# A change to a kernel

A Trainium2 kernel in Tile. Each change is traced through the code before it is run; then its result is given, and at the end why.

## The inputs

From the reference program:

~~~python
D_MODEL = 1024
BATCH = 1
SEQ = 2048
DEPTH = 1
DEC_BATCH = 8
DEC_SEQ = 16
PAST_LEN = 512
CHUNK = 64
Q_BLOCK = 128
EPS = 1e-6
D_SSD = 512
SSD_HEAD_DIM = 64
N_SSD_HEADS = D_SSD // SSD_HEAD_DIM
N_SSD_GROUPS = 2
SSD_HEADS_PER_GROUP = N_SSD_HEADS // N_SSD_GROUPS
D_STATE = 128
SSD_CONV_W = 4
SSD_CONV_DIM = D_SSD + 2 * N_SSD_GROUPS * D_STATE
D_FOX = 512
FOX_HEAD_DIM = 64
N_FOX_HEADS = D_FOX // FOX_HEAD_DIM
FOX_SCALE = FOX_HEAD_DIM ** -0.5
D_MIX = D_SSD + D_FOX
IN_COLS = D_SSD + SSD_CONV_DIM + N_SSD_HEADS + 3 * D_FOX + N_FOX_HEADS
D_FF = 2816
FFN_CONV_W = 3
kernel_name = 'hymba_ssd_fox_convffn_stream_step'
_drawn_inputs = setup_inputs
def setup_inputs(seed: int = 0) -> dict:
    key = jax.random.key(seed)
    ks = jax.random.split(key, 24)
    f32 = jnp.float32
    nrm = lambda k, shape, s=1.0: jax.random.normal(k, shape, f32) * s
    dt0 = jnp.exp(jax.random.uniform(ks[12], (DEPTH, N_SSD_HEADS), f32) * (math.log(0.1) - math.log(0.001)) + math.log(0.001))
    return {
        'x_prompt': nrm(ks[0], (BATCH, SEQ, D_MODEL)),
        'x_sample': nrm(ks[1], (DEC_BATCH, DEC_SEQ, D_MODEL)),
        'cache_fox_k': nrm(ks[2], (DEPTH, DEC_BATCH, PAST_LEN, N_FOX_HEADS, FOX_HEAD_DIM)),
        'cache_fox_v': nrm(ks[3], (DEPTH, DEC_BATCH, PAST_LEN, N_FOX_HEADS, FOX_HEAD_DIM)),
        'cache_fox_logf': jax.nn.log_sigmoid(nrm(ks[4], (DEPTH, DEC_BATCH, PAST_LEN, N_FOX_HEADS)) + 3.0),
        'state_ssd': nrm(ks[5], (DEPTH, DEC_BATCH, N_SSD_HEADS, SSD_HEAD_DIM, D_STATE), 0.5),
        'state_ssd_conv': nrm(ks[6], (DEPTH, DEC_BATCH, SSD_CONV_W - 1, SSD_CONV_DIM)),
        'state_ffn_conv': nrm(ks[7], (DEPTH, DEC_BATCH, FFN_CONV_W - 1, 2 * D_FF)),
        'norm1_g': 1.0 + nrm(ks[8], (DEPTH, D_MODEL), 0.02),
        'w_in': nrm(ks[9], (DEPTH, D_MODEL, IN_COLS), D_MODEL ** -0.5),
        'ssd_conv_w': nrm(ks[10], (DEPTH, SSD_CONV_W, SSD_CONV_DIM), SSD_CONV_W ** -0.5),
        'ssd_conv_b': nrm(ks[11], (DEPTH, SSD_CONV_DIM), 0.02),
        'ssd_dt_bias': dt0 + jnp.log(-jnp.expm1(-dt0)),
        'ssd_a_log': jnp.log(jax.random.uniform(ks[13], (DEPTH, N_SSD_HEADS), f32, 1.0, 16.0)),
        'ssd_d': 1.0 + nrm(ks[14], (DEPTH, N_SSD_HEADS), 0.1),
        'ssd_norm_g': 1.0 + nrm(ks[15], (DEPTH, D_SSD), 0.02),
        'fox_f_bias': jax.random.uniform(ks[16], (DEPTH, N_FOX_HEADS), f32, 1.0, 5.0),
        'w_out': nrm(ks[17], (DEPTH, D_MIX, D_MODEL), D_MIX ** -0.5),
        'norm2_g': 1.0 + nrm(ks[18], (DEPTH, D_MODEL), 0.02),
        'w_up': nrm(ks[19], (DEPTH, D_MODEL, 2 * D_FF), D_MODEL ** -0.5),
        'ffn_conv_w': nrm(ks[20], (DEPTH, FFN_CONV_W, 2 * D_FF), FFN_CONV_W ** -0.5),
        'ffn_conv_b': nrm(ks[21], (DEPTH, 2 * D_FF), 0.02),
        'w_down': nrm(ks[22], (DEPTH, D_FF, D_MODEL), D_FF ** -0.5),
        'final_norm_g': 1.0 + nrm(ks[23], (D_MODEL,), 0.02),
    }
def setup_inputs(seed=0):
    import zlib
    import numpy as np
    out = dict(_drawn_inputs(seed))
    spreads = {}
    factors = {'cache_fox_logf': 8.203,
     'ssd_norm_g': 3.718,
     'norm2_g': 2.874,
     'ffn_conv_b': 4.457,
     'final_norm_g': 8.437}
    for name, (base, spread) in spreads.items():
        noise = np.random.default_rng([zlib.crc32(name.encode()), seed]).standard_normal(out[name].shape)
        drawn = base * np.exp(spread * noise) if base else spread * noise
        out[name] = __import__('jax').numpy.asarray(drawn.astype(out[name].dtype))
    for name, factor in factors.items():
        out[name] = (out[name] * factor).astype(out[name].dtype)
    return out
~~~

## The kernel

This version passes the check below. Parts that the changes do not touch are left out, as marked.

~~~python
from contextlib import ExitStack
import concourse.bass as bass
import concourse.tile as tile
from concourse import mybir
from concourse.masks import make_identity
from concourse._compat import with_exitstack
F32 = mybir.dt.float32
F32R = mybir.dt.float32r
BF16 = mybir.dt.bfloat16
AF = mybir.ActivationFunctionType
ALU = mybir.AluOpType
AX = mybir.AxisListType
PSUM = bass.MemoryType.PSUM
DRAM = bass.MemoryType.DRAM
P = 128
D = 1024
KT = D // P
SEQ = 2048
NB = 8
NT = 16
PAST = 512
TOK = SEQ + NB * NT
NTILE = TOK // P
SMP = NTILE - 1
H = 8
HD = 64
FF = 2816
NFF = FF // P
EPS = 1e-6
NEG = -1.0e30
C_Z, C_X, C_DT, C_Q, C_K, C_V, C_F = 0, 512, 1536, 1544, 2056, 2568, 3080
PAD1 = 4
PAD2 = 2
NPART = 4
FPARTS = [
    [(0, 384, False), (384, 768, False)],
    [(768, 1152, False), (1152, 1536, False)],
    [(1536, 1920, False), (1920, 2048, True)],
]
GRP = 2
KB = 4
DQ = "sass"
YB = 9
WB = 6
XB = 1
QB = 4
PB = 5
WA = 3
LEAD = 4
def win_width(w, pad):
    return pad + (w[1] - w[0]) + (P if w[2] else 0)
def win_tiles(w):
    return [c for c in range(w[0] // P, w[1] // P)] + ([SMP] if w[2] else [])
@with_exitstack
def hybrid_step(ctx: ExitStack, tc: tile.TileContext, i: dict, o: dict):
    nc = tc.nc
    V, S, G, T = nc.vector, nc.scalar, nc.gpsimd, nc.tensor
    dma, dW, dS, dA = ({"s": nc.sync, "a": nc.scalar, "g": nc.gpsimd}[x].dma_start for x in DQ)
    ctx.enter_context(nc.allow_non_contiguous_dma(reason="small layout moves"))
    dram = ctx.enter_context(tc.tile_pool(name="dram", bufs=1, space=DRAM))
    q1_d = dram.tile([H, 2, HD, SEQ], F32, name="q1_d")
    q2_d = dram.tile([H, 68, SEQ], F32, name="q2_d")
    k1_d = dram.tile([H, 2, HD, SEQ], F32, name="k1_d")
    k2_d = dram.tile([H, 68, SEQ], F32, name="k2_d")
    qs_d = dram.tile([4, P, P], F32, name="qs_d")
    z_d = dram.tile([NTILE, P, 512], F32, name="z_d")
    xb_d = dram.tile([NTILE, P, 8, P], F32, name="xb_d")
    mix_d = dram.tile([NTILE, P, KT, P], F32, name="mix_d")
    h_d = dram.tile([NTILE, P, D], F32, name="h_d")
    ac_d = dram.tile([NTILE, H, P], F32, name="ac_d")
    sf_d = dram.tile([2, NB, H, PAST], F32, name="sf_d")
    kT_d = o["p_fox_kT"]
    const = ctx.enter_context(tc.tile_pool(name="const", bufs=1))
    ident = const.tile([P, P], F32, name="ident")
    make_identity(nc, ident)
    mhalf = const.tile([P, 4], F32, name="mhalf")
    V.memset(mhalf, -0.5)
    B = ExitStack()
    cb = B.enter_context(tc.tile_pool(name="cb", bufs=1, side="right"))
    ones = cb.tile([P, P], F32, name="ones")
    V.memset(ones, 1.0)
    g1c = cb.tile([P, KT], F32, name="g1c")
    nc.scalar.dma_start(g1c, i["g1c"])
    def split(src, hi, lo, heng, leng):
        if heng is S:
            S.copy(hi, src)
        else:
            heng.tensor_copy(hi, src)
        leng.tensor_sub(lo, src, hi.bitcast(F32))
    def split2(src, hi, lo, leng):
        S.copy(hi, src)
        m = src.shape[1] // 2
        for c in (slice(0, m), slice(m, 2 * m)):
            leng.tensor_sub(lo[:, c], src[:, c], hi[:, c].bitcast(F32))
    def rsq(ss, n):
        G.tensor_scalar(ss, ss, 1.0 / n, EPS, op0=ALU.mult, op1=ALU.add)
        G.tensor_tensor(ss, ss, mhalf[:, 0:ss.shape[1]], op=ALU.pow)
    def mm3(ps, whi, wlo, wt, W, n):
        for k in range(n):
            T.matmul(ps[:, :W], whi(k), wt[:, 0, k, :W], start=k == 0, stop=False)
            T.matmul(ps[:, :W], whi(k), wt[:, 1, k, :W], start=False, stop=False)
            T.matmul(ps[:, :W], wlo(k), wt[:, 0, k, :W], start=False, stop=k == n - 1)
    def h3(ap):
        return ap.rearrange("p (h d) -> p h d", h=8)
    def b8(ap):
        return ap.unsqueeze(2).to_broadcast([P, 8, 64])
    A = ExitStack()
    bp = B.enter_context(tc.tile_pool(name="b", bufs=1, side="right"))
    psb = B.enter_context(tc.tile_pool(name="psb", bufs=1, space=PSUM, side="right"))
    ap_ = A.enter_context(tc.tile_pool(name="a", bufs=1, reuse_waits="tile"))
    psa = A.enter_context(tc.tile_pool(name="psa", bufs=1, space=PSUM, reuse_waits="tile"))
    def at(shape, tag, bufs, dt=F32):
        return ap_.tile(shape, dt, tag=tag, name=tag, bufs=bufs)
    def mmt():
        return psa.tile([P, 512], F32, tag="mm", name="mm", bufs=3)
    def tpt():
        return psa.tile([P, 512], F32, tag="mm", name="tp", bufs=3)
    def bt_(shape, tag, bufs, dt=F32):
        return bp.tile(shape, dt, tag=tag, name=tag, bufs=bufs)
    def pss():
        return psb.tile([P, 512], F32, tag="s", name="s", bufs=4)
    wins_of = {}
    def part_windows(p):
        t0 = p * 512
        return [(t0, t0 + 256, False), (t0 + 256, t0 + 512, p == 0)]
    def a_head(p):
        first = p == 0
        prev = wins_of[p - 1][-1] if p else None
        wins_of[p] = []
        todo = []
        for e, w in enumerate(part_windows(p)):
            todo.append((e, w, w[0] // P, 2, PAD1, i["xTw"][w[0] // 256]))
            if w[2]:
                todo.append((e, w, SMP, 1, PAD1 + w[1] - w[0], i["xTs"]))
        def load(e, w, c0, n, col, xsrc):
            xTs = []
            for kk in range(0, KT, 4):
                xT = at([P, 4, 256], "qk" if first and e and n == 2 else "xT", 2)
                dma(xT[:, :, :n * P], xsrc[:, kk:kk + 4])
                xTs.append(xT)
            return xTs
        def sizes_by_columns(n, xTs):
            sq = at([P, 2, 4, 256], "cmw", WA)
            for kk in range(2):
                S.activation(sq[:, kk, :, :n * P], xTs[kk][:, :, :n * P], AF.Square)
            pz = tpt()
            for c in range(n):
                for k in range(KT):
                    T.matmul(pz[:, c:c + 1], sq[:, k // 4, k % 4, c * P:(c + 1) * P], ones[:, 0:1], start=k == 0, stop=k == KT - 1)
            ss = at([P, 2], "ss", 4)
            V.tensor_scalar(ss[:, 0:n], pz[:, 0:n], 1.0 / D, EPS, op0=ALU.mult, op1=ALU.add)
            G.tensor_tensor(ss[:, 0:n], ss[:, 0:n], mhalf[:, 0:n], op=ALU.pow)
            return [ss[:, c:c + 1] for c in range(n)]
        def sizes(c):
            ss = at([P, 2], "ss", 4)
            for hf in range(2):
                xt = at([P, 512], "xt", XB)
                dA(xt, i["xr"][c][:, hf * 512:(hf + 1) * 512])
                S.activation(xt, xt, AF.Square, accum_out=ss[:, hf:hf + 1])
            V.tensor_add(ss[:, 0:1], ss[:, 0:1], ss[:, 1:2])
            rsq(ss[:, 0:1], D)
            return ss[:, 0:1]
        def diagonals(ss):
            dgs = []
            for x in ss:
                dg = at([P, P], "dg", 2)
                S.activation(dg, ident, AF.Identity, scale=x)
                dgs.append(dg)
            return dgs
        def rows(e, w, c0, n, col, xsrc, xTs, dgs):
            N = n * P
            if col == PAD1:
                W = win_width(w, PAD1)
                wt = at([P, 2, KT, W], f"nT{e}", 1, F32R)
                if not e and first:
                    V.memset(wt[:, :, :, 0:PAD1].bitcast(F32), 0.0)
                else:
                    pw, pt = wins_of[p][0] if e else prev
                    ed = PAD1 + pw[1] - pw[0]
                    V.tensor_copy(wt[:, :, :, 0:PAD1], pt[:, :, :, ed - PAD1:ed].bitcast(F32))
                wins_of[p].append((w, wt))
            wt = wins_of[p][e][1]
            pr = tpt()
            for c in range(n):
                T.matmul(pr[:, c * P:(c + 1) * P], ones, dgs[c], start=True, stop=True)
            for kk in range(0, KT, 4):
                xT = xTs[kk // 4]
                for k in range(4):
                    V.scalar_tensor_tensor(xT[:, k, :N], xT[:, k, :N], g1c[:, kk + k:kk + k + 1], pr[:, :N],
                                           op0=ALU.mult, op1=ALU.mult)
                split(xT[:, :, :N], wt[:, 0, kk:kk + 4, col:col + N], wt[:, 1, kk:kk + 4, col:col + N], S,
                      V if kk else G)
                if not kk:
                    yield
        if first:
            for t in todo:
                xTs = load(*t)
                dgs = diagonals(sizes_by_columns(t[3], xTs))
                yield
                for _ in rows(*t, xTs, dgs):
                    pass
                yield
            return
        xTs = load(*todo[0])
        ss = [sizes(todo[0][2] + c) for c in range(4)]
        yield
        dgs = diagonals(ss[0:2])
        yield
        yield from rows(*todo[0], xTs, dgs)
        xTs = load(*todo[1])
        dgs = diagonals(ss[2:4])
        yield
        yield from rows(*todo[1], xTs, dgs)
        yield
    def gates(p, dtf):
        n = 5 if p == 0 else 4
        cs = [SMP] if p == 0 else []
        t = at([P, 5, 16], "g_t", 1)
        u = at([P, 5, 16], "g_u", 1)
        s = at([P, 5, 16], "g_s", 1)
# ... lines 221 to 227 left out
        V.tensor_scalar_add(s, u, 2.0)
        V.reciprocal(s, s)
        V.tensor_mul(s, s, u)
        V.tensor_mul(z, s, s)
        V.tensor_scalar_mul(ac, z, 1.0 / 17)
        for m in (15, 13, 11, 9, 7, 5, 3):
            V.scalar_tensor_tensor(ac, ac, 1.0 / m, z, op0=ALU.add, op1=ALU.mult)
        V.scalar_tensor_tensor(ac, ac, 1.0, s, op0=ALU.add, op1=ALU.mult)
        V.tensor_scalar_max(t, t, 0.0)
        V.scalar_tensor_tensor(t, ac, 2.0, t, op0=ALU.mult, op1=ALU.add)
        ld = at([P, 5, 16], "g_ld", 1)[:, :n]
        V.tensor_mul(ld[:, :, 0:8], t[:, :, 0:8], abc[:, None, :].to_broadcast([P, n, 8]))
# ... lines 240 to 246 left out
        pc = tpt()
        T.matmul(pc[:, 0:64], tri, ld[:, 0:4].rearrange("p c x -> p (c x)"), start=True, stop=True)
        T.matmul(pc[:, 128:192], ones, ld[:, 0:4].rearrange("p c x -> p (c x)"), start=True, stop=True)
        if p == 0:
            T.matmul(pc[:, 64:80], btri, ld[:, 4], start=True, stop=True)
            T.matmul(pc[:, 192:208], blk2, ld[:, 4], start=True, stop=True)
        ct = at([P, 2, 5, 16], "g_ct", 1)[:, :, :n]
        V.tensor_copy(ct, pc[:, 0:256].rearrange("p (a c x) -> p a c x", a=2, x=16)[:, :, :n])
        tp_ = at([P, 5, 8], "g_tp", 1)[:, :n]
        V.tensor_sub(tp_, ct[:, 1, :, 0:8], ct[:, 0, :, 0:8])
        regs = [(slice(0, 4), slice(4 * p, 4 * p + 4))] + ([(slice(4, 5), slice(SMP, SMP + 1))] if p == 0 else [])
        for a, b in regs:
            V.tensor_copy(dt_t[:, b], t[:, a, 0:8])
# ... lines 260 to 265 left out
        V.tensor_copy(an[:, 0:8 * n].rearrange("p (c h) -> p c h", h=8), ct[:, 0, :, 0:8])
        pr = tpt()
        T.transpose(pr[0:8 * n, 0:P], an[:, 0:8 * n], ident)
        ar = at([40, P], "g_ar", 1)
        V.tensor_copy(ar[0:8 * n], pr[0:8 * n, 0:P])
        dS(ac_d[4 * p:4 * p + 4].rearrange("c h p -> (c h) p"), ar[0:32])
        if p == 0:
            dS(ac_d[SMP], ar[32:40])
        nf = at([P, 4, 8], "g_nf", 1)
        for c in range(4):
            V.scalar_tensor_tensor(nf[:, c], ct[:, 0, c, 8:16], -1.0, car, op0=ALU.mult, op1=ALU.subtract)
            V.tensor_add(car, car, ct[:, 1, c, 8:16])
        nh = at([P, 2, 32], "g_nh", 1, F32R)
        split(nf.rearrange("p c h -> p (c h)"), nh[:, 0], nh[:, 1], V, V)
        yield
        for a in range(2):
            pr = tpt()
            for c in range(4):
                T.transpose(pr[0:8, c * P:(c + 1) * P], nh[:, a, c * 8:(c + 1) * 8].bitcast(F32), ident)
            fr = at([8, 512], "g_2k", 1)
            V.tensor_copy(fr, pr[0:8])
            dS(k2_d[:, 64 + a, p * 512:(p + 1) * 512], fr)
        yield
# ... lines 289 to 292 left out
        pd = tpt()
        T.matmul(pd[:, 0:64], ones, dm.rearrange("p b h -> p (b h)"), start=True, stop=True)
        S.activation(decs.rearrange("p b h -> p (b h)"), pd[:, 0:64], AF.Exp)
        clf = at([P, 512], "xT", 2)
        dma(clf[:, 0:256], i["clf"])
        pc = tpt()
        T.matmul(pc[:, 0:256], tri, clf[:, 0:256], start=True, stop=True)
        T.matmul(pc[:, 256:512], ones, clf[:, 0:256], start=True, stop=True)
        lcs = pc[:, 0:256].rearrange("p (b c h) -> p b c h", c=4, h=8)
        ltt = pc[:, 256:512].rearrange("p (b c h) -> p b c h", c=4, h=8)
# ... lines 303 to 305 left out
        for c in range(4):
            V.scalar_tensor_tensor(snf[:, :, :, c], lcs[:, :, c, :], -1.0, cto, op0=ALU.mult, op1=ALU.subtract)
            V.tensor_add(cto, cto, ltt[:, :, c, :])
        snh = at([P, 2, 256], "g_2k", 1, F32R)
        split(snf.rearrange("p b h c -> p (b h c)"), snh[:, 0], snh[:, 1], V, V)
        yield
        pr = tpt()
        for a in range(4):
            T.transpose(pr[:, a * P:(a + 1) * P], snh[:, a // 2, (a % 2) * P:(a % 2 + 1) * P].bitcast(F32), ident)
        snr = at([P, 512], "xT", 2)
        V.tensor_copy(snr, pr)
        for a in range(4):
            dS(sf_d[a // 2, 4 * (a % 2):4 * (a % 2) + 4].rearrange("b h (c p) -> (b h c) p", p=P), snr[:, a * P:(a + 1) * P])
        ow8 = at([P, 8, NB], "g_ow8", 1)
        V.tensor_mul(ow8, cto.rearrange("p b h -> p h b"), blkb[:, None, :].to_broadcast([P, 8, NB]))
        ow = at([P, 8], "g_ow", 1)
        V.tensor_reduce(ow, ow8, op=ALU.add, axis=AX.X)
        V.scalar_tensor_tensor(ow, ct[:, 0, 4, 8:16], -1.0, ow, op0=ALU.mult, op1=ALU.subtract)
        owh = at([P, 2, 8], "g_owh", 1, F32R)
        split(ow, owh[:, 0], owh[:, 1], V, V)
        yield
        pr = tpt()
        for a in range(2):
            T.transpose(pr[0:8, a * P:(a + 1) * P], owh[:, a].bitcast(F32), ident)
        V.tensor_copy(nfs, pr[0:8, 0:256].rearrange("p (a t) -> p a t", a=2))
    def a_body(p):
        wins = wins_of[p]
        def proj_tm(src, n, use):
            wm = []
# ... lines 335 to 354 left out
        def use_v(half):
            def f(ps, c):
                vt = at([P, 256], "ev", 3)
                S.copy(vt, ps[:, 0:256])
                dS(o["v"][c][:, half * 256:(half + 1) * 256], vt)
                if half == 1:
                    V.tensor_copy(dtf[:, 4 if c == SMP else c % 4], ps[:, 256:272])
            return f
        def use_z(half):
            def f(ps, c):
                th = at([P, 256], "ev", 3)
                S.activation(th, ps[:, 0:256], AF.Tanh, scale=0.5)
                zt = at([P, 256], "ev", 3)
                V.scalar_tensor_tensor(zt, th, 1.0, ps[:, 0:256], op0=ALU.add, op1=ALU.mult)
                dS(z_d[c][:, half * 256:(half + 1) * 256], zt)
            return f
# ... lines 371 to 374 left out
        def load_cm(ct):
            raw = at([P, 4 * 272], "craw", 2)
            dW(raw[:, 0:D], i["w_cm"][ct])
            wc = at([P, 2, KT, P], "cmw", WA, F32R)
            split2(raw[:, 0:D].rearrange("p (k c) -> p k c", c=P), wc[:, 0], wc[:, 1], G)
            return wc
        def proj_cm(ct, use, pad):
            wc = load_cm(ct)
            for w, wt in wins:
                W = win_width(w, PAD1) - PAD1 + pad
# ... lines 385 to 459 left out
    def ssd_chunk(c):
        smp = c == SMP
        xb = bt_([P, 8, P], "xb", 1)
        dma(xb, xb_d[c])
        zt = bt_([P, 512], "zt", 1)
# ... lines 465 to 473 left out
        for g in range(2):
            T.matmul(pb[:, 256 + g * P:256 + (g + 1) * P], xb[:, 4 + g], xb[:, 6 + g], start=True, stop=True)
        yield
        bs = bt_([P, 512], "bs", 1)
# ... lines 478 to 496 left out
        py = pss()
        for h in range(8):
            for hf in range(2):
                T.matmul(py[hf * 64:(hf + 1) * 64, h * 64:(h + 1) * 64], sg[:, h, hf * 64:(hf + 1) * 64],
                         xd[:, h * 64:(h + 1) * 64], start=True, stop=True)
        yield
        V.tensor_add(yt, yt, py)
        po = pss()
        if not smp:
            for g in range(2):
                T.matmul(po[:, g * 256:(g + 1) * 256], xb[:, 6 + g], sst[:, g * 256:(g + 1) * 256], start=True, stop=True)
            pn = pss()
            for g in range(2):
                T.matmul(pn[:, g * 256:(g + 1) * 256], bt[:, g * P:(g + 1) * P], xe[:, g * 256:(g + 1) * 256], start=True, stop=True)
            V.tensor_mul(h3(sst), h3(sst), b8(dec[:, c]))
            V.tensor_add(sst, sst, pn)
        else:
            for b in range(NB):
# ... lines 515 to 518 left out
                V.tensor_copy(cm.rearrange("p g (t b) -> p g t b", b=NB)[:, :, :, b],
                              xb[:, 6:8].rearrange("p g (t b) -> p g t b", b=NB)[:, :, :, b])
                xeb = bt_([P, 512], "pr", PB)
                V.tensor_scalar_mul(xeb, xe, blkb[:, b:b + 1])
                yield
                for g in range(2):
                    T.matmul(po[:, g * 256:(g + 1) * 256], cm[:, g], s0[:, g * 256:(g + 1) * 256],
                             start=b == 0 and g == 0, stop=b == NB - 1 and g == 1, skip_group_check=True)
                pn = pss()
                for g in range(2):
                    T.matmul(pn[:, g * 256:(g + 1) * 256], bt[:, g * P:(g + 1) * P], xeb[:, g * 256:(g + 1) * 256],
                             start=True, stop=True)
                V.tensor_mul(h3(s0), h3(s0), b8(decs[:, b]))
                V.tensor_add(s0, s0, pn)
# ... lines 533 to 535 left out
        V.tensor_add(yt, yt, xd)
        V.scalar_tensor_tensor(yt, yt, 0.5, zt, op0=ALU.mult, op1=ALU.mult)
        yield
        ss = bt_([P, 2], "ss", 2)
# ... lines 540 to 543 left out
        for g in range(2):
            gs = slice(g * 256, (g + 1) * 256)
            V.scalar_tensor_tensor(yt[:, gs], yt[:, gs], ss[:, g:g + 1], ngB[:, gs], op0=ALU.mult, op1=ALU.mult)
        yield
        pt = pss()
# ... lines 549 to 552 left out
        if c == SMP - 1:
            dS(o["p_ssdT"], sst)
    def load_k(h, kb):
        k12 = bt_([P, 2, 528], "k12", KB, F32R)
        cc = slice(kb * 512, (kb + 1) * 512)
        dma(k12[:, 0, 0:512].bitcast(F32), k1_d[h].rearrange("a d k -> (a d) k")[:, cc])
        dma(k12[0:68, 1, 0:512].bitcast(F32), k2_d[h, :, cc])
        return k12
    def load_ks(h, kb):
        ks = bt_([P, 512], "ks", 3, F32R)
        dma(ks[0:68].bitcast(F32), k2_d[h, :, kb * 512:(kb + 1) * 512])
        return ks
    def load_v(h, kb):
        vr = bt_([P, 4, P], "v", 3)
        e = h % 2 * HD
        G.memset(vr[:, :, HD - e:2 * HD - e], 1.0)
        dma(vr[:, :, e:e + HD], o["v"][4 * kb:4 * kb + 4, :, h * HD:(h + 1) * HD].rearrange("c p d -> p c d"))
        return vr
    def load_q(h, qb):
        q12 = bt_([P, 2, 512], "q12", QB, F32R)
        cc = slice(qb * 512, (qb + 1) * 512)
        dma(q12[:, 0].bitcast(F32), q1_d[h].rearrange("a d k -> (a d) k")[:, cc])
        dma(q12[0:68, 1].bitcast(F32), q2_d[h, :, cc])
        return q12
    mhs = [cb.tile([P, 4, 68], F32R, name=f"mh{e}") for e in range(2)]
    for mh in mhs:
        V.memset(mh[:, :, 0:64].bitcast(F32), 0.0)
        V.memset(mh[:, :, 64:66].bitcast(F32), 1.0)
    def s_phase(h, qb, done, rest):
        q12 = load_q(h, qb)
        nm = bt_([P, 4, 4], "nm", 2)
        n = 0
        for kb in range(qb + 1):
            ks = load_ks(h, kb)
            for qi in range(4):
                if n == 2 and rest:
                    rest.pop()()
                n += 1
                W = (qi + 1) * P if kb == qb else 512
                ps = pss()
                qs = slice(qi * P, (qi + 1) * P)
                T.matmul(ps[:, :W], q12[0:68, 1, qs], ks[0:68, :W], start=True, stop=kb != qb)
                if kb == qb:
                    T.matmul(ps[:, W - P:W], identb, maskT, start=False, stop=True)
                V.tensor_reduce(nm[:, qi, kb:kb + 1], ps[:, :W], op=ALU.max, axis=AX.X, negate=True)
                yield
        nb = qb + 1
        if nb > 1:
            M = bt_([P, 4], "M", 2)
            V.tensor_reduce(M, nm[:, :, :nb], op=ALU.min, axis=AX.X)
        else:
            M = nm[:, :, 0]
        mh = mhs[h % 2]
        split(M, mh[:, :, 66], mh[:, :, 67], V, V)
        def shift():
            pt = pss()
            for c in range(4):
                T.transpose(pt[0:68, c * P:(c + 1) * P], mh[:, c].bitcast(F32), ident)
            V.tensor_copy(q12[64:68, 1], pt[64:68])
            done.append(q12)
        rest.append(shift)
    pv_ins = []
    late, chores, exps = [], [], []
    def weigh(pv, vr, jj, of, pr, first, last, end):
        m = T.matmul(pv[:, of:512], vr[:, jj], pr[:, :512 - of], start=first, stop=last)
        pv_ins.append(m.ins)
        if last:
            end()
    def t_phase(h, qb, q12, yl, dn):
        pv = []
        order = [qb] + list(range(qb))
        def end():
            e = h % 2
            rs, ot = slice(e * 64, e * 64 + 64), slice(64 - e * 64, 128 - e * 64)
            S.copy(yl[rs], pv[0][rs])
            S.copy(dn[rs], pv[0][ot])
            if e:
                for a in range(4):
                    chores.append(lambda cc=slice(a * P, (a + 1) * P): V.reciprocal(dn[:, cc], dn[:, cc]))
                chores.append(norm)
        def norm():
            V.tensor_mul(yl, yl, dn)
            dS(mix_d[4 * qb:4 * qb + 4, :, 4 + h // 2, :].rearrange("c p t -> p c t"), yl.rearrange("p (c t) -> p c t", t=P))
        for kb in order:
            kk = load_k(h, kb)
            vr = load_v(h, kb)
            for jj in range(4):
                of = jj * P if kb == qb else 0
                W = 512 - of
                js = slice(jj * P, (jj + 1) * P)
                ps = pss()
                T.matmul(ps[:, :W], kk[:, 0, js], q12[:, 0, of:], start=True, stop=False)
                T.matmul(ps[:, :W], kk[0:68, 1, js], q12[0:68, 1, of:], start=False, stop=kb != qb)
                if kb == qb:
                    T.matmul(ps[:, 0:P], maskT, identb, start=False, stop=True)
                pr = bt_([P, 528], "pr", PB)
                exps.append(S.activation(pr[:, :W], ps[:, :W], AF.Exp).ins)
                first = kb == qb and jj == 0
                while len(late) >= (3 if late and late[0][0] == "first" else 2):
                    kind, a, x = late.pop(0)
                    if kind == "first":
                        a.append(psb.tile([P, 512], F32, tag="pv", name="pv", bufs=1))
                    weigh(a[0], *x)
                late.append(("first" if first else "", pv, (vr, jj, of, pr, first, kb == order[-1] and jj == 3, end)))
                yield
    def t_rest():
        while late:
            kind, a, x = late.pop(0)
            weigh(a[0], *x)
        while chores:
            chores.pop(0)()
    def attention():
        done, rest = [], []
        heads = [(p, h) for p in range(NPART) for h in range(H)]
        size = [4 * (p + 1) for p, h in heads]
        def scores():
            for p, h in heads:
                yield from s_phase(h, p, done, rest)
            rest.pop()()
        ahead = scores()
        at_s, cum = 0, 0
        for n, (p, h) in enumerate(heads):
            if h % 2 == 0:
                yl = bt_([P, 512], "yl", 2)
                dn = bt_([P, 512], "rdb", 2)
            if n == 0:
                for _ in range(size[0] + LEAD):
                    next(ahead, None)
                    at_s += 1
                    yield None
            k = 0
            nxt = size[n + 1] if n + 1 < len(heads) else 0
            for _ in t_phase(h, p, done[n], yl, dn):
                k += 1
                if chores:
                    chores.pop(0)()
                while at_s < cum + size[n] + nxt * k // size[n] + LEAD:
                    next(ahead, None)
                    at_s += 1
                yield p
            cum += size[n]
            while len(done) <= n + 1 < len(heads):
                next(ahead, None)
        t_rest()
    def sample_attention():
        ex = bt_([P, 8, NT], "yt", 1)
        keep = bt_([P, NT], "keep", 1)
        G.affine_select(ex, bh3, pattern=[[-NT, 8], [-1, NT]], compare_op=ALU.is_ge, fill=0.0, base=0, channel_multiplier=1)
        V.tensor_reduce(keep, ex.rearrange("p h t -> p t h"), op=ALU.add, axis=AX.X)
        sm = bt_([P, NT], "sm", 1)
        V.tensor_scalar(sm, keep, 1.0, -NEG, op0=ALU.subtract, op1=ALU.mult)
        eh = bt_([64, P], "zt", 1, F32R)
        V.memset(eh.bitcast(F32), 0.0)
# ... lines 706 to 712 left out
        HW = (PAST + NT) // 2
        par = bt_([P, 2], "par", 1)
        for e in range(2):
            V.tensor_reduce(par[:, e:e + 1], bh3[:, :, 0].rearrange("p (j e) -> p e j", e=2)[:, e], op=ALU.add, axis=AX.X)
        qTs = bt_([P, 4, P], "xd", 1)
        dma(qTs, qs_d.rearrange("j p t -> p j t"))
# ... lines 719 to 722 left out
        for e in range(2):
            rs = slice(e * 64, (e + 1) * 64)
            for j in range(4):
                V.tensor_copy(qbd[rs, :, j, e * NT:(e + 1) * NT], qTs[rs, j].rearrange("p (t b) -> p b t", b=NB))
        for b in range(NB):
# ... lines 728 to 743 left out
            for e in range(2):
                cc = slice(e * HW, (e + 1) * HW)
                for j in range(4):
                    T.matmul(ps[e][32 * j:32 * j + 32, :HW], qbd[:, b, j], kT[j][:, cc], start=True, stop=False,
                             tile_position=(0, 32 * j))
                T.matmul(ps[e][:, :HW], eh, nfb[:, cc], start=False, stop=True)
            yield
            V.tensor_add(ps[1][:, HW - NT:HW], ps[1][:, HW - NT:HW], sm)
            nm = bt_([P, 8], "snm", 2)
            for e in range(2):
                V.tensor_reduce(nm[:, e:e + 1], ps[e][:, :HW], op=ALU.max, axis=AX.X, negate=True)
            V.tensor_tensor(nm[:, 2:3], nm[:, 0:1], nm[:, 1:2], op=ALU.min)
            pr = bt_([P, PAST + NT], "pr", PB)
            for e in range(2):
                S.activation(pr[:, e * HW:(e + 1) * HW], ps[e][:, :HW], AF.Exp, bias=nm[:, 2:3], accum_out=nm[:, 3 + e:4 + e])
            V.tensor_add(nm[:, 5:6], nm[:, 3:4], nm[:, 4:5])
            V.reciprocal(nm[:, 5:6], nm[:, 5:6])
            V.tensor_scalar_mul(nm[:, 6:8], par, nm[:, 5:6])
            yield
            pk = pss()
            for c in range(4):
                T.transpose(pk[:, c * P:(c + 1) * P], pr[:, c * P:(c + 1) * P], ident)
            pT = bt_([P, 512], "pr", PB)
            S.copy(pT, pk)
            pk = pss()
            T.transpose(pk[0:NT, 0:P], pr[:, PAST:], ident)
            pt5 = bt_([NT, P], "bs", 1)
            V.tensor_copy(pt5, pk[0:NT, 0:P])
# ... lines 772 to 790 left out
    def out_weights():
        raws = {}
        def load(k):
            raws[k] = op.tile([P, D], F32, tag="raw", name="raw", bufs=2)
            dma(raws[k], i["w_out"][0, k * P:(k + 1) * P, :])
        load(0)
        load(1)
        yield ("wait", 3)
        for k in range(KT):
            w = op.tile([P, 2, D], F32R, tag="wo", name="wo", bufs=KT)
# ... lines 801 to 803 left out
            if k + 2 < KT:
                load(k + 2)
            yield ("wait", 2)
    def out_proj(c, after=None):
        mr = op.tile([P, KT, P], F32, tag="raw", name="raw", bufs=2)
        mx = op.tile([P, 2, KT, P], F32R, tag="mx", name="mx", bufs=2)
        for ks in ([slice(0, KT - 1), slice(KT - 1, KT)] if 12 <= c < 16 else [slice(0, KT)]):
            dA(mr[:, ks], mix_d[c][:, ks])
            split(mr[:, ks], mx[:, 0, ks], mx[:, 1, ks], S, V)
        y = op.tile([P, D], F32, tag="y", name="y", bufs=1)
        dA(y, i["xr"][c])
        ps = [pso.tile([P, 512], F32, tag="dn", name="dn") for _ in range(2)]
        def part(e, k):
            cc = slice(e * 512, (e + 1) * 512)
            T.matmul(ps[e], mx[:, 0, k], wo[k][:, 0, cc], start=k == 0, stop=False)
            T.matmul(ps[e], mx[:, 0, k], wo[k][:, 1, cc], start=False, stop=False)
            T.matmul(ps[e], mx[:, 1, k], wo[k][:, 0, cc], start=False, stop=k == KT - 1)
# ... lines 821 to 837 left out
    def prep(w, early=False):
        W = win_width(w, PAD2)
        wt = nTp.tile([P, 2, KT, W], F32R, tag="nT", name="nT")
# ... lines 841 to 847 left out
        for c in win_tiles(w):
            col = PAD2 + c * P - w[0] if c != SMP else sb
            nt = tp.tile([P, D], F32, tag="nt", name="nt")
            ss = tp.tile([P, 2], F32, tag="ss", name="ss")
            if early:
                dA(nt, h_d[c])
                for e in range(2):
                    jk = tp.tile([P, 512], F32, tag="ac0", name="ac")
# ... lines 856 to 858 left out
            else:
                src = yp.tile([P, D], F32, tag="y", name="y")
# ... lines 861 to 865 left out
            for kk in range(2):
                ptt = psm.tile([P, 4, P], F32, tag="mm", name="tp")
# ... lines 868 to 871 left out
    def load_w(src):
        raw = rp.tile([P, D], F32, tag="raw", name="raw")
        dW(raw, src)
        wr = bp3.tile([P, 2, D], F32R, tag="w", name="wr", bufs=WB)
        split(raw, wr[:, 0], wr[:, 1], S, G)
        return wr
    def up(f, wg, ht, base, w, wt):
        W = win_width(w, PAD2)
# ... lines 880 to 882 left out
        for e in range(2):
            ct = f + e * NFF
            ps = psm.tile([P, 512], F32, tag="mm", name="mm")
            wc = wg[e].rearrange("p a (k c) -> p a k c", c=P)
            mm3(ps, lambda k: wc[:, 0, k, :], lambda k: wc[:, 1, k, :], wt, W, KT)
            ac = tp.tile([P, 512], F32, tag=f"ac{e}", name="ac")
# ... lines 889 to 904 left out
    def down(g, tiles):
        for n, c in enumerate(tiles):
            for e in range(2):
                cc = slice(e * 512, (e + 1) * 512)
                ps = psd.tile([P, 512], F32, tag="dn", name="dn")
                ts_ = slice(n * P, (n + 1) * P)
                for x, (ht, wd) in enumerate(g):
                    T.matmul(ps, ht[:, 0, ts_], wd[:, 0, cc], start=x == 0, stop=False)
                    T.matmul(ps, ht[:, 0, ts_], wd[:, 1, cc], start=False, stop=False)
                    T.matmul(ps, ht[:, 1, ts_], wd[:, 0, cc], start=False, stop=x == len(g) - 1)
                V.tensor_add(ys_[c][:, cc], ys_[c][:, cc], ps)
    def finish(c):
        y = ys_.pop(c)
        nt = tp.tile([P, D], F32, tag="nt", name="nt")
        ss = tp.tile([P, 2], F32, tag="ss", name="ss")
        S.activation(nt, y, AF.Square, accum_out=ss[:, 0:1])
        rsq(ss[:, 0:1], D)
        for e in range(2):
            cc = slice(e * 512, (e + 1) * 512)
            V.scalar_tensor_tensor(y[:, cc], y[:, cc], ss[:, 0:1], gfB[:, cc], op0=ALU.mult, op1=ALU.mult)
            dS(o["y"][c][:, cc], y[:, cc])
    def ffn_part(x):
        part = FPARTS[x]
# ... lines 928 to 930 left out
        for f0 in range(0, NFF, GRP):
            fs = range(f0, f0 + GRP)
            hts, wgs = {}, {}
            def begin(f):
                hts[f] = bp3.tile([P, 2, len(tiles) * P], F32R, tag="ht", name="ht", bufs=4)
                wgs[f] = [load_w(i["w_up"][f + e * NFF]) for e in range(2)]
            def one_up(f, k):
                return up(f, wgs[f], hts[f], k * len(win_tiles(part[0])) * P, *wins[k])
            if f0 == 0 or f0 + GRP >= NFF:
                for f in fs:
                    begin(f)
                    ins = one_up(f, 0)
                if f0 == 0 and x == 0:
                    with tc.issue_after(ins):
                        for c in tiles:
                            ys_[c] = yp.tile([P, D], F32, tag="y", name="y")
                            dA(ys_[c], h_d[c])
                if f0 == 0 and x > 0:
                    prep(part[1])
                    wins.append(nwin[-1])
                for f in fs:
                    one_up(f, 1)
# ... lines 953 to 957 left out
            g = [(hts[f], load_w(i["w_down"][0, f * P:(f + 1) * P, :])) for f in fs]
            if f0 + GRP >= NFF and not last:
                prep(FPARTS[x + 1][0])
            down(g, tiles)
# ... lines 962 to 965 left out
    head0 = a_head(0)
    next(head0)
    next(head0)
    tri = cb.tile([P, P], F32, name="tri")
    G.affine_select(tri, ones, pattern=[[1, P]], compare_op=ALU.is_ge, fill=0.0, base=0, channel_multiplier=-1)
    blkb = cb.tile([P, NB], F32, name="blkb")
    V.tensor_reduce(blkb, ident.rearrange("p (t b) -> p b t", b=NB), op=ALU.add, axis=AX.X)
    blk2 = cb.tile([P, NT, NB], F32, name="blk2")
    V.tensor_copy(blk2, blkb[:, None, :].to_broadcast([P, NT, NB]))
    blk2 = blk2.rearrange("p t b -> p (t b)")
    btri = cb.tile([P, P], F32, name="btri")
    G.affine_select(btri, blk2, pattern=[[1, P]], compare_op=ALU.is_ge, fill=0.0, base=0, channel_multiplier=-1)
    o3 = ones.rearrange("p (b t) -> p b t", t=NT)
    bh3 = cb.tile([P, 8, NT], F32, name="bh3")
    G.affine_select(bh3, o3, pattern=[[-NT, 8], [0, NT]], compare_op=ALU.is_ge, fill=0.0, base=0, channel_multiplier=1)
    G.affine_select(bh3, bh3, pattern=[[NT, 8], [0, NT]], compare_op=ALU.is_ge, fill=0.0, base=NT - 1, channel_multiplier=-1)
    identb = cb.tile([P, P], BF16, name="identb")
    V.tensor_copy(identb, ident)
    maskT = cb.tile([P, P], BF16, name="maskT")
    V.memset(maskT, 0.0)
    G.affine_select(maskT, maskT, pattern=[[-1, P]], compare_op=ALU.is_ge, fill=NEG, base=0, channel_multiplier=1)
    cw1 = cb.tile([P, 8, 5], F32, name="cw1")
    dma(cw1, i["cw1"])
    V.tensor_scalar_mul(cw1, cw1, 0.5)
    b16 = cb.tile([P, 16], F32, name="b16")
    dma(b16[:, 0:8], i["ssd_dt_bias"][0:1, :].to_broadcast([P, 8]))
    dma(b16[:, 8:16], i["fox_f_bias"][0:1, :].to_broadcast([P, 8]))
    abc = cb.tile([P, 8], F32, name="abc")
# ... lines 994 to 996 left out
    dbc = cb.tile([P, 8], F32, name="dbc")
    dma(dbc, i["ssd_d"][0:1, :].to_broadcast([P, 8]))
    ngB = cb.tile([P, 512], F32, name="ngB")
    dma(ngB, i["ssd_norm_g"][0:1, :].to_broadcast([P, 512]))
    cs1 = cb.tile([P, 8, 27], F32, name="cs1")
    dt_t = cb.tile([P, NTILE, 8], F32, name="dt_t")
    acs = cb.tile([P, NTILE, 8], F32, name="acs")
    te = cb.tile([P, NTILE, 8], F32, name="te")
    ea = cb.tile([P, NTILE, 8], F32, name="ea")
    dec = cb.tile([P, 16, 8], F32, name="dec")
    decs = cb.tile([P, NB, 8], F32, name="decs")
    car = cb.tile([P, 8], F32, name="car")
    V.memset(car, 0.0)
    nfs = cb.tile([8, 2, P], F32, name="nfs")
    sst = cb.tile([P, 512], F32, name="sst")
    V.memset(sst, 0.0)
    sc1 = cb.tile([P, 8, 3, NB], F32, name="sc1")
# ... lines 1014 to 1017 left out
            wj = cw1[:, :, j:j + 1].to_broadcast([P, 8, NB])
            if j == 0:
                V.tensor_mul(sc1[:, :, t], s1[:, :, t + j], wj)
            else:
                tmp = at([P, 8, NB], "g_dm", 1)
                V.tensor_mul(tmp, s1[:, :, t + j], wj)
                V.tensor_add(sc1[:, :, t], sc1[:, :, t], tmp)
    def constant_rows():
        cst = bt_([2, 2, 512], "q12", QB)
        V.memset(cst[:, 0], 1.0)
        V.memset(cst[:, 1], 0.0)
        for row, v in ((q2_d[:, 64:66], 0), (q2_d[:, 66:68], 1), (k2_d[:, 66:68], 0)):
            for c in range(4):
                dma(row.rearrange("h r k -> r h k")[:, :, c * 512:(c + 1) * 512], cst[:, v:v + 1].to_broadcast([2, H, 512]))
    def chain(*gs):
        for g in gs:
            yield from g
    def chunks(*cs):
        return chain(*(ssd_chunk(c) for c in cs))
    def part_steps(p):
        body = bodies[p]
        hd = a_head(p + 1) if p + 1 < NPART else None
        for k, c in enumerate(body):
            if c is None:
                break
            if k in (12, 40) and hd:
                next(hd)
            yield c
        if not hd:
            return
        next(hd)
        yield ("wait", 1)
        next(hd)
        yield ("wait", 3)
        next(hd)
        yield ("wait", 1)
        next(hd)
        bodies.append(a_body(p + 1))
        for c in bodies[p + 1]:
            if c is None:
                return
            yield c
    def out_steps():
        A.close()
        open_out()
        yield from out_weights()
        for c in [SMP] + list(range(11)):
            yield from out_proj(c)
    F = ExitStack()
    O = ExitStack()
    def open_out():
        nonlocal tp, op, pso
        tp = F.enter_context(tc.tile_pool(name="t3", bufs=2, reuse_waits="tile"))
        op = O.enter_context(tc.tile_pool(name="op", bufs=1, reuse_waits="tile"))
        pso = O.enter_context(tc.tile_pool(name="pso", bufs=3, space=PSUM, reuse_waits="tile"))
    fill = [(0, 157.0, 20), (1, 140.0, 80), (2, 140.0, 172), (3, 69.0, 216), (4, 132.0, 318)]
    sides = {0: (sample_attention, 5 * NB + 1), 1: (lambda: chunks(SMP, 0, 1, 2), 49), 2: (lambda: chunks(3, 4, 5, 6, 7), 51),
             3: (lambda: chunks(*range(8, 16)), 81)}
    with tc.manual_schedule(engines={nc.tensor.engine}):
        bodies = [a_body(0)]
        for k, c in enumerate(bodies[0]):
            if c is None:
                break
            if k < 4:
                next(head0)
            if k == 12:
                constant_rows()
# ... lines 1085 to 1089 left out
        for u in att:
            if u is None:
                credit += 3.0
            else:
# ... lines 1094 to 1101 left out
                while given < total * cnt // (32 * (u + 1)):
                    next(side, None)
                    given += 1
                if hold:
                    hold -= 1
                    continue
                if gen is not None:
                    start = fill[stage - 1][2] if stage else 0
                    credit += fill[stage][1] / (fill[stage][2] - start)
            while gen is not None and credit > 0 and not hold:
                c = next(gen, None)
                if c is None:
                    stage += 1
# ... lines 1115 to 1119 left out
        for _ in side:
            pass
        if gen is not None:
            for _ in gen:
                pass
    B.close()
    one = F.enter_context(tc.tile_pool(name="o3", bufs=1, side="right", reuse_waits="tile"))
    g2B = one.tile([P, D], F32, name="g2B")
    dA(g2B, i["norm2_g"][0:1, :].to_broadcast([P, D]))
    yp = F.enter_context(tc.tile_pool(name="y3", bufs=YB, side="right", reuse_waits="tile"))
    nTp = F.enter_context(tc.tile_pool(name="nT2", bufs=2, side="right", reuse_waits="tile"))
    psm = F.enter_context(tc.tile_pool(name="psm3", bufs=5, space=PSUM, side="right", reuse_waits="tile"))
    for w, cs in zip(FPARTS[0], ((11, 12, 13), (14, 15))):
        prep(w, True)
        for c in cs:
            for _ in out_proj(c, None if c >= 12 else pv_ins[-1]):
                pass
    gfB = one.tile([P, D], F32, name="gfB")
    dA(gfB, i["final_norm_g"].rearrange("(a d) -> a d", a=1).to_broadcast([P, D]))
    cw2 = one.tile([P, 2 * NFF, 4], F32, name="cw2")
    dA(cw2, i["cw2"])
    s2 = tp.tile([P, 2 * NFF, 2, NB], F32, tag="nt", name="s2")
    dA(s2, i["st2"])
    sc2 = one.tile([P, 2 * NFF, 2, NB], F32, name="sc2")
    tm2 = tp.tile([P, 2 * NFF, NB], F32, tag="ac0", name="tm2")
# ... lines 1145 to 1149 left out
    cs2 = one.tile([P, 2 * NFF, 18], F32, name="cs2")
    O.close()
    rp = F.enter_context(tc.tile_pool(name="r3", bufs=3, reuse_waits="tile"))
    bp3 = F.enter_context(tc.tile_pool(name="b3", bufs=1, reuse_waits="tile"))
    psd = F.enter_context(tc.tile_pool(name="psd3", bufs=3, space=PSUM, reuse_waits="tile"))
# ... lines 1155 to 1157 left out
def _lay_in(x):
    import numpy as np
    x = {k: np.asarray(v) for k, v in x.items()}
    def tiles_cm(w):
        n = w.shape[1] // P
        return w.reshape(KT, P, n, P).transpose(2, 1, 0, 3)
    def tiles_tm(w):
        return w.reshape(KT, P, w.shape[1]).transpose(1, 0, 2)
# ... lines 1166 to 1168 left out
    a = {
# ... lines 1170 to 1172 left out
        "w_cm": np.concatenate([tiles_cm(w[:, C_Q:C_K]), tiles_cm(w[:, C_K:C_V]), tiles_cm(w[:, C_X:C_DT])]).reshape(16, P, D),
        "w_tm0": tiles_tm(np.concatenate([w[:, C_V + 256:C_F], w[:, C_DT:C_Q], w[:, C_F:]], axis=1)),
        "w_tm": np.stack([tiles_tm(w[:, c:c + 256]) for c in (C_V, C_Z, C_Z + 256)]),
        "w_up": tiles_cm(x["w_up"][0]).reshape(2 * NFF, P, D),
        "g1c": x["norm1_g"][0].reshape(KT, P).T,
        "cw1": np.concatenate([x["ssd_conv_w"][0], x["ssd_conv_b"]]).reshape(5, 8, P).transpose(2, 1, 0),
        "cw2": np.concatenate([x["ffn_conv_w"][0], x["ffn_conv_b"]]).reshape(4, 2 * NFF, P).transpose(2, 1, 0),
# ... lines 1180 to 1189 left out
_OUTS = [("y", (NTILE, P, D)), ("v", (NTILE, P, 512)), ("p_fox_kT", (4, P, SEQ)), ("s_fox_kT", (4, P, P)),
# ... lines 1191 to 1193 left out
    def sample(a):
        return a.reshape(NT, NB, *a.shape[1:]).swapaxes(0, 1)
# ... lines 1196 to 1210 left out
def kernel(**inputs):
# ... lines 1212 to 1216 left out
    arrays, ins, outs = {}, {}, {}
    for name, a in _lay_in(inputs).items():
        arrays[f"in_{name}"] = a
        ins[name] = nc.dram_tensor(f"in_{name}", a.shape, _mybir.dt.from_np(a.dtype), kind="ExternalInput").ap()
    for name, shape in _OUTS:
        outs[name] = nc.dram_tensor(f"out_{name}", shape, _mybir.dt.float32, kind="ExternalOutput").ap()
# ... lines 1223 to 1227 left out
~~~

## The check

Each version is built for the chip and then run in the instruction-level simulator with its race detector on. The run must end, and the outputs must be finite and agree with the reference within bounds. A version can fail by a data race, a semaphore race, a deadlock, NaN or inf, wrong values, a read of memory that it has not written, or a refusal by the build. The simulator fills memory that was never written with NaN and refuses most reads of bytes that still belong to an earlier tile. Tile gives a tile its slot at its first write; tiles of one tag take their slots in the order in which the code first writes them, while other ready work may be reordered; a deadlock over slots is found when the kernel is built. The race detector takes semaphore waits and drains, with what follows from them, as order. Queue order serves between TensorE's matmuls and transposes, except in the row-tile case below; on another engine it does not order a compute instruction's write after an earlier compute instruction's read, whatever the distance. It also counts as data races, when nothing orders them, two engines on one PSUM bank and 32-partition quadrant, reads included; two matmuls from different row tiles of one tiling mode into one bank and quadrant; and two Pool instructions in which different Q7 cores both read or both write the same 16 partitions, the cores being counted from each operand's start partition. A wait on an engine's compute instruction covers its earlier compute instructions. Most reads of SBUF or PSUM bytes last written under another tensor's name are refused, padding included.

## Change 1, to the kernel above

~~~diff
--- before.py
+++ after.py
@@ -119,7 +119,7 @@
         return bp.tile(shape, dt, tag=tag, name=tag, bufs=bufs)
     def pss():
         return psb.tile([P, 512], F32, tag="s", name="s", bufs=4)
-    wins_of = {}
+    wins_of, maxs = {}, []
     def part_windows(p):
         t0 = p * 512
         return [(t0, t0 + 256, False), (t0 + 256, t0 + 512, p == 0)]
@@ -186,8 +186,11 @@
             for kk in range(0, KT, 4):
                 xT = xTs[kk // 4]
                 for k in range(4):
-                    V.scalar_tensor_tensor(xT[:, k, :N], xT[:, k, :N], g1c[:, kk + k:kk + k + 1], pr[:, :N],
-                                           op0=ALU.mult, op1=ALU.mult)
+                    with ExitStack() if first else tc.issue_after(maxs[-1]):
+                        V.scalar_tensor_tensor(xT[:, k, :N], xT[:, k, :N], g1c[:, kk + k:kk + k + 1], pr[:, :N],
+                                               op0=ALU.mult, op1=ALU.mult)
+                    if k == 1 and not first:
+                        yield
                 split(xT[:, :, :N], wt[:, 0, kk:kk + 4, col:col + N], wt[:, 1, kk:kk + 4, col:col + N], S,
                       V if kk else G)
                 if not kk:
@@ -594,7 +597,7 @@
                 T.matmul(ps[:, :W], q12[0:68, 1, qs], ks[0:68, :W], start=True, stop=kb != qb)
                 if kb == qb:
                     T.matmul(ps[:, W - P:W], identb, maskT, start=False, stop=True)
-                V.tensor_reduce(nm[:, qi, kb:kb + 1], ps[:, :W], op=ALU.max, axis=AX.X, negate=True)
+                maxs.append(V.tensor_reduce(nm[:, qi, kb:kb + 1], ps[:, :W], op=ALU.max, axis=AX.X, negate=True).ins)
                 yield
         nb = qb + 1
         if nb > 1:
@@ -628,8 +631,11 @@
             S.copy(dn[rs], pv[0][ot])
             if e:
                 for a in range(4):
-                    chores.append(lambda cc=slice(a * P, (a + 1) * P): V.reciprocal(dn[:, cc], dn[:, cc]))
+                    chores.append(lambda cc=slice(a * P, (a + 1) * P): recip(dn[:, cc]))
                 chores.append(norm)
+        def recip(x):
+            with tc.issue_after(maxs[-1]):
+                V.reciprocal(x, x)
         def norm():
             V.tensor_mul(yl, yl, dn)
             dS(mix_d[4 * qb:4 * qb + 4, :, 4 + h // 2, :].rearrange("c p t -> p c t"), yl.rearrange("p (c t) -> p c t", t=P))
~~~

### Trace

1. The diff, hunk by hunk.
 - Hunk 1: `wins_of, maxs = {}, []` adds a Python list. No memory is touched.
 - Hunk 2, in `rows`: each `V.scalar_tensor_tensor` on `xT` is traced under `tc.issue_after(maxs[-1])` when not `first`, and a new `yield` follows `k == 1` in each half `kk`. Touches tag "xT", the PSUM tile `pr` of tag "mm", and the number of steps of `a_head`.
 - Hunk 3, in `s_phase`: the `.ins` of the max reduction is appended to `maxs`. Same operands, same PSUM tag "s".
 - Hunk 4, in `t_phase`: the four reciprocal chores go through `recip(x)`, under `tc.issue_after(maxs[-1])`. Touches `dn`, tag "rdb".

2. Hunks 1 and 3: is `maxs` non-empty at every use, and is `.ins` valid? `exps.append(S.activation(...).ins)` and `pv_ins.append(m.ins)` use the same attribute. For part 0, `rows` takes `ExitStack()`, so `maxs` is not indexed. Part 1's head is driven from `part_steps(0)`. The loop `for u in att` gets its first `yield None` only after `next(ahead, None)`, and `s_phase` appends before it yields. The printed `next(gen, None)` lies inside that loop, so one entry exists. The set-up lines 1085 to 1089 are left out. The reduction's operands are unchanged, so no legality question arises.

3. Hunk 4: can the extra edge close a cycle? The edge goes from an already traced VectorE reduction to a VectorE reciprocal traced later. The reduction waits for its score matmuls, whose operands come from `ks` and `q12`, and not from this `dn`. `chores` run in order, four `recip` and then `norm`, so `V.tensor_mul(yl, yl, dn)` still follows in the trace and keeps its data dependence on `dn`. `x` is bound per lambda through the default argument `cc`, and `dn` is that of the same `t_phase` call. The edge always points backwards in trace order, so with data edges alone it closes no cycle, and the bytes read and written are the same; slot waits are not looked at in this step.

4. Hunk 2, the edge alone: does it change data? `xT[:, k, :N]` is read and written in place, with one PSUM input, `pr`. The operands are as before. The edge delays instructions on one engine only. No new operand and no new tile arise from it.

5. Hunk 2, the yield. How many steps does `a_head(p)` take for p >= 1, and how many does its driver take? Before the change:
 - yield 1 after `load(*todo[0])` and `sizes`;
 - yield 2 after `diagonals(ss[0:2])`;
 - yield 3 inside `rows(*todo[0])` at `if not kk: yield`;
 - yield 4 after the second `load` and `diagonals(ss[2:4])`;
 - yield 5 inside `rows(*todo[1])`;
 - yield 6 at the end.
 The driver `part_steps` calls `next(hd)` at `k in (12, 40)` and four times after the loop: six in all. That matches exactly.

6. After the change each `rows` yields three times: kk=0 at k=1, kk=0 after the split, and kk=4 at k=1. The steps become 1, 2, then 3, 4, 5 in the first window, 6 after the second `load`, then 7, 8, 9 in the second window, and 10 at the end. `part_steps` is printed in full and is in no hunk, and `hd` is local to it. Six calls stop at yield 6. The second window's `rows` has not begun. `bodies.append(a_body(p + 1))` follows at once, and nothing later advances `hd`; the next `part_steps` makes a new one for p + 2. For `first` the loop `for _ in rows(...): pass` drains every yield, so part 0 stays whole.

7. What is missing for part 1? `wins_of[p].append((w, wt))` runs inside `rows` when `col == PAD1`. Only the call with e=0 has run, so `wins_of[1]` holds one entry, the window (512, 768) with its tile of tag "nT0". The "nT1" tile for tokens 768 to 1023 is never made. `a_body(1)` has `wins = wins_of[p]` and `proj_cm` loops `for w, wt in wins`, so it projects one window. The rest of `a_body` is left out, but no printed line supplies the second window. At least half of part 1's q, k, v, x and z would never reach DRAM, and attention for part 1 would load those columns.

8. Does the failure come earlier than such a read, at the build? Take `a_head(2)`, started by `part_steps(1)`. Its second line gives `prev = wins_of[1][-1]`. In the passing code that was the "nT1" tile. Here it is part 1's "nT0" tile, because the list has one entry.
 Then `rows` with e=0 runs `wt = at([P, 2, KT, W], f"nT{e}", 1, F32R)`: tag "nT0", one slot. The first write to this new tile is
 `V.tensor_copy(wt[:, :, :, 0:PAD1], pt[:, :, :, ed - PAD1:ed].bitcast(F32))`
 with `pt` the older "nT0" tile. With W = 260, `ed` is 4 + 256 = 260, so columns 256 to 259 of the old tile are read.
 The new tile gets its slot at this write. The only slot of the tag belongs to the old tile, whose release depends on all of its accessors. This copy is one of them. The copy thus waits for a slot that is freed only after the copy.

9. Is that copy surely reached? A body with one window may have fewer steps, so `k` might not reach 12 or 40 in `part_steps(1)`. Even with neither hit, the four unconditional calls remain. The copy is traced on the third call, after yield 2 and before the first new yield. So it is emitted with 4, 5 or 6 calls. `hd` exists because p + 1 = 2 < `NPART`. Part 1's own copy at e=0 reads `wins_of[0][-1]`, an "nT1" tile, and is harmless; the trouble begins at part 2.

10. Other tiles dropped by the unfinished generator: the last `xT` and `dg` tiles have a writer and no reader. They can be released after their writer, so they do not block their tags. The decisive cycle is on "nT0" alone.

11. Weighing. Certain on every schedule: the head stops four steps short, so window 1 of part 1 is not made, and part 2's halo copy asks for the single "nT0" slot while reading the tile that holds it. A slot deadlock is found when the kernel is built, before any simulated read of the unwritten DRAM columns of step 7. Ranked second is that unwritten read or the NaN from it. A Python failure in the left-out part of `a_body` with one window cannot be excluded, but no printed line shows one. The forecast is a deadlock over slots at build.

Verdict before the run: it deadlocks (chance of passing: 2 in 100).

### Result

The version deadlocked.

~~~text
DeadlockException: Deadlock detected!
Tile cm_5164 (needed by I-5165, InstMemset from kernel.py::521) is waiting for a slot of tag 'cm' (without tag= or offset=, a tile's tag is its name) of pool 'b' (bufs=1); all of that tag's slots are held by cm_5100.
Tile nT0_4684 (needed by I-4685, InstTensorCopy from kernel.py::180) is waiting for a slot of tag 'nT0' (without tag= or offset=, a tile's tag is its name) of pool 'a' (bufs=1); all of that tag's slots are held by nT0_2718.
Tile xb_5880 (needed by I-5881, InstDMACopy from kernel.py::466) is waiting for a slot of tag 'xb' (without tag= or offset=, a tile's tag is its name) of pool 'b' (bufs=1); all of that tag's slots are held by xb_4705.
Tile zt_5882 (needed by I-5883, InstDMACopy from kernel.py::468) is waiting for a slot of tag 'zt' (without tag= or offset=, a tile's tag is its name) of pool 'b' (bufs=1); all of that tag's slots are held by zt_4707.
Tile q12_5720 (needed by I-5721, InstDMACopy from kernel.py::577) is waiting for a slot of tag 'q12' (without tag= or offset=, a tile's tag is its name) of pool 'b' (bufs=4); all of that tag's slots are held by q12_4176, q12_4591, q12_4771, q12_5300.
Tile craw_5125 (needed by I-5126, InstDMACopy from kernel.py::380) is waiting for a slot of tag 'craw' (without tag= or offset=, a tile's tag is its name) of pool 'a' (bufs=2); all of that tag's slots are held by craw_4930, craw_5050.
Tile cmw_4932 (needed by I-4933, InstTensorCopy from kernel.py::91) is waiting for a slot of tag 'cmw' (without tag= or offset=, a tile's tag is its name) of pool 'a' (bufs=3); all of that tag's slots are held by cmw_4826, cmw_4832, cmw_4926.
Tile k12_5243 (needed by I-5244, InstDMACopy from kernel.py::519) is waiting for a slot of tag 'k12' (without tag= or offset=, a tile's tag is its name) of pool 'b' (bufs=4); all of that tag's slots are held by k12_4754, k12_5018, k12_5098, k12_5162.
[cut]
~~~

## Trying a fix

Steps 5 to 8 found this. `nT0_4684` is the new tile of the halo copy I-4685 at line 180, and the sole slot is held by `nT0_2718`, the tile `pt` of step 8. The cut message's other tags queue behind it. The driver has to supply ten advances.

~~~diff
--- before.py
+++ after.py
@@ -1052,11 +1052,8 @@
         if not hd:
             return
-        next(hd)
-        yield ("wait", 1)
-        next(hd)
-        yield ("wait", 3)
-        next(hd)
-        yield ("wait", 1)
-        next(hd)
+        for _ in range(4):
+            next(hd)
+            yield ("wait", 1)
+            next(hd)
         bodies.append(a_body(p + 1))
         for c in bodies[p + 1]:
~~~

Two advances in the body and eight after it reach yield 10, so both windows exist before `a_body(p + 1)` and part 2's halo copy reads an "nT1" tile. A pause follows each new yield. The waits total 4 instead of 5, in four pauses instead of three; likely the part ends no later for attention, though the lines that read them are left out. The remaining risk is that shifted order or an `issue_after` edge that the first deadlock hid. Chance of passing: 86 in 100.

The patched version passed the check.

The pass confirms that ten advances cure the fault for the check; the patched version was not run on a chip. It keeps every hunk of the change and pauses after each new `yield`. It gives up the old pause of 3 between the windows, and the waits total 4 instead of 5. That attention is served no later rests on left-out lines, as the try says. That each body reaches `k` of 12 and 40, which supplies two of the ten advances, rests on left-out lines of `a_body` too; the pass bears it out. The try's statement that the other tags queue behind "nT0" is an inference, since the message is cut and lists the waits without linking them. Removing the new `yield` alone would be another place to mend. No run tested the `issue_after` edges alone.

## Why change 1 failed

The deciding rule comes from the check's text and from Tile: a tile gets its slot at its first write, and the slot's former tile is released only after all of its accessors. A first write that reads the former tile of a one-slot tag therefore waits for itself. Before the change, six `next` calls met six yields, so the last entry of each finished `wins_of` list was an "nT1" tile, and the copy into "nT0" read another tag.

On a chip. The build stops while the instructions are being ordered, so no program exists and nothing reaches a chip.

The trace in hindsight. The verdict was right. Step 6 decided it, with six calls against ten yields, and step 8 carried it to the "nT0" slot; both hold. The result settles that the build stops at that copy, and that the left-out part of `a_body` raised no Python error first, the doubt of step 11. Steps 2 and 7 leaned on left-out lines of the set-up and of `a_body`. The unwritten DRAM columns of step 7 were never reached in a run; they have the same root, and the patched version, which takes all ten steps, makes the second window.

To carry over. When a change adds a `yield` to a generator that a driver advances by a fixed number of `next` calls, count the yields on each path against those calls, and see which tiles the unfinished part would have made. A tile whose first write reads the previous tile of its own one-slot tag cannot be scheduled.
